# A change to a kernel

A Trainium2 kernel in raw Bass. Each change is traced through the code before it is run; then its result is given, and at the end why.

## The inputs

From the reference program:

~~~python
D_MODEL = 1024
BATCH = 1
SEQ = 512
DEPTH = 2
MIX_WIDTH = D_MODEL
A_WIDTH = MIX_WIDTH // 2
B_WIDTH = MIX_WIDTH - A_WIDTH
A_HEADS = 4
A_V_HEAD = A_WIDTH // A_HEADS
A_QK_HEAD = A_V_HEAD // 2
B_HEAD = 64
B_Q_HEADS = B_WIDTH // B_HEAD
B_KV_HEADS = 2
B_REP = B_Q_HEADS // B_KV_HEADS
GRID_W = 64
ROPE_THETA = 10000.0
NUM_BUCKETS = 32
MAX_DISTANCE = 128
Q_BLOCK = 128
EPS = 1e-6
SPLIT_SIZES = [A_WIDTH, A_WIDTH, A_WIDTH, A_WIDTH,
               B_WIDTH, B_KV_HEADS * B_HEAD, B_KV_HEADS * B_HEAD, B_WIDTH]
IN_COLS = sum(SPLIT_SIZES)
SPLIT_POINTS = [int(v) for v in np.cumsum(SPLIT_SIZES)[:-1]]
N_META = 16
BLOCK = 128
A_HEADS_2 = 8
A_HEAD_DIM = 64
IDX_HEADS = 8
IDX_DIM = 64
TOPK_MAX = 256
N_BUCKETS = 32
B_HEADS = 4
B_QK_DIM = 128
B_V_DIM = 256
ROPE_BASE = 10000.0
C_HEADS = 16
C_HEAD_DIM = 64
D_FF = 2816
CONV_WIDTH = 3
A_Q = A_HEADS_2 * A_HEAD_DIM
A_IQ = IDX_HEADS * IDX_DIM
B_QK = B_HEADS * B_QK_DIM
B_V = B_HEADS * B_V_DIM
EVEN_OUT = A_Q + B_V
def setup_inputs(seed=0):
    out = dict(first_inputs(seed))
    for name, value in second_inputs(seed + 1).items():
        if name != "x":
            out[name + "_2"] = value
    return out
def setup_inputs(seed=0):
    import zlib
    import numpy as np
    out = dict(_drawn_inputs(seed))
    spreads = {}
    factors = {'q_norm_g': 7.156,
     'k_norm_g': 6.982,
     'even_gn_gain_2': 3.692,
     'ffn_conv_b_2': 8.0,
     'rel_bias_2': 3.351}
    for name, (base, spread) in spreads.items():
        noise = np.random.default_rng([zlib.crc32(name.encode()), seed]).standard_normal(out[name].shape)
        drawn = base * np.exp(spread * noise) if base else spread * noise
        out[name] = __import__('jax').numpy.asarray(drawn.astype(out[name].dtype))
    for name, factor in factors.items():
        out[name] = (out[name] * factor).astype(out[name].dtype)
    return out
~~~

## The kernel

This version passes the check below. Parts that the changes do not touch are left out, as marked.

~~~python
import math
from contextlib import ExitStack
import numpy as np
import concourse.bass as bass
from concourse import mybir
F32 = mybir.dt.float32
F32R = mybir.dt.float32r
ACT = mybir.ActivationFunctionType
ALU = mybir.AluOpType
AX = mybir.AxisListType
P = 128
D = 1024
KD = D // P
SEQ = 512
NB1 = SEQ // P
META = 16
TOK = META + SEQ
NB2 = -(-TOK // P)
PAD = NB2 * P
FRONT = 272
EPS = 1e-6
DEPTH = 2
A_HEADS, A_DV, A_DQK = 4, 128, 64
# ... lines 24 to 32 left out
R_HEADS, R_DK, R_DV = 4, 128, 256
# ... lines 34 to 49 left out
        self.sem, self.base = sem, COUNT_START
    def at(self, n):
        return self.base + n
# ... lines 53 to 80 left out
    before = (n[:, None] < n[None, :]).astype(f)
# ... lines 82 to 89 left out
def open_core(nc, ctx, dram):
# ... lines 91 to 96 left out
    def sb(name, shape, dt=F32, side=None, into=ctx):
        tile = into.enter_context(nc.sbuf_tensor(own(name), shape, dt, side=side))
        if -(-4 * math.prod(shape[1:]) // ROW_UNIT) % 2:
            into.enter_context(nc.sbuf_tensor(own("row_pad"), [P, ROW_UNIT // 4], F32, side=side))
        return tile
    def ps(name, shape, into=ctx):
        return into.enter_context(nc.psum_tensor(own(name), shape, F32))
    def count(name):
        counter = Count(ctx.enter_context(nc.semaphore(name)))
        c.counters.append(counter)
        return counter
    c.sb, c.ps, c.count = sb, ps, count
# ... lines 109 to 111 left out
    c.eye, c.may_see, c.rank_mask, c.logit_mask, c.before, c.from_key_on, c.flip = (
        c.square[:, i, :] for i in range(7))
# ... lines 114 to 144 left out
    c.mixed = count("mixed")
# ... lines 146 to 173 left out
    c.first_summed = count("first_summed")
# ... lines 175 to 192 left out
    c.inner_hi = count("inner_hi")
    c.qk_taken = count("qk_taken")
# ... lines 195 to 200 stand in the diff
    c.z_exp = count("z_exp")
    c.z_log = count("z_log")
    c.plus_made = count("plus_made")
    c.plus_hi = count("plus_hi")
    c.plus_lo_dve = count("plus_lo_dve")
    c.plus_lo_pool = count("plus_lo_pool")
    c.rest_ready = count("rest_ready")
    c.stick_made = count("stick_made")
    c.y_hi = count("y_hi")
    c.y_lo = count("y_lo")
# ... lines 211 to 227 left out
        count(name) for name in ("index_keys", "index_added", "rank_step", "bias_first", "bias_next", "bias_rest"))
# ... lines 229 to 232 left out
        count(name) for name in ("tables_landed", "lines_stored", "lines_repeated", "bias_landed"))
# ... lines 234 to 257 left out
        product, seg, i, _ = self.list[g]
# ... lines 259 to 265 left out
        c, product = self.c, self.list[g][0]
# ... lines 267 to 274 left out
        c, product = self.c, self.list[g][0]
# ... lines 276 to 280 left out
        c, product = self.c, self.list[g][0]
# ... lines 282 to 287 left out
        c, product = self.c, self.list[g][0]
# ... lines 289 to 294 left out
def stream(c, pe, bank, times, blocks=4):
# ... lines 296 to 298 left out
    def __init__(self, eng, counter, start=0):
        self.eng, self.counter, self.n = eng, counter, start
# ... lines 301 to 322 left out
def wide_tile(pe, out, weight, w_hi, w_lo, act_hi, act_lo, chunks, split, before_chunk=None, between=None):
    banks = out if isinstance(out, tuple) else joining_banks(out, split)
# ... lines 325 to 334 left out
def row_tile(pe, out, at, u, v, w_hi, w_lo, act_hi, act_lo, chunks, before_chunk=None, between=None):
# ... lines 336 to 351 left out
def product_stage(c, product, acts, split, ring, ahead, solo=False):
# ... lines 353 to 437 left out
def led_product_stage(c, product, src, tokens, gain, split, update=None, side=None, opened=False, total=None, summed=False, held=None,
# ... lines 439 to 448 left out
    SUMS, COLUMNS = 6, 7
# ... lines 450 to 463 left out
    with ExitStack() as stage:
# ... lines 465 to 469 left out
        norm = Rstd(c, stage, lambda k: src[:, k, :], tokens, squares=side.room_for_squares() if side is not None else None, total=total, whole=True,
                    spread=wide if spread is None else spread, side=None if held is None else "right", summed=summed, held=held,
                    tree=update.mix if update is not None else None)
        parts = Parts(c, stage if held is None else held, src, tokens, gain, room=whole, side=None if held is None else "right")
        last_split = first + n_panels - (1 if held is None else 0)
        banks = c.ps("product_banks", [P, 8 if update is None else COLUMNS, 512], stage)
# ... lines 476 to 505 left out
        with nc.Block() as block:
# ... lines 507 to 593 left out
            def _(pe):
# ... lines 595 to 613 left out
                def open_by_chunk():
# ... lines 615 to 618 left out
                    head, behind = ([at for at in opening if (at < in_first) == early] for early in (True, False))
# ... lines 620 to 687 left out
        self.c, self.x, self.mix = c, x, mix
# ... lines 689 to 705 left out
    mix = update.mix
# ... lines 707 to 712 left out
        norm = Rstd(c, stage, lambda k: halves(psum[k % RING], SEQ), SEQ, columns=False, spread=update.spread, last_on_pe=True, shape=two)
# ... lines 714 to 928 left out
def output_stage(c, last):
    nc = c.nc
    out = c.dram["out"]
    RING, UNITS = 6, 2 * NB1
    with ExitStack() as stage:
        rows = [c.sb(f"out_rows{n}", [P, 512], into=stage) for n in range(UNITS)]
        root, rstd = (c.sb(f"out_{what}", [P, NB1], into=stage) for what in ("root", "rstd"))
# ... lines 936 to 985 left out
    at = lambda t, n: t[:, SEQ * n:SEQ * (n + 1)]
# ... lines 987 to 1011 left out
def diff_stage(c, cell, y, sliding, neg_lam, lines, late, parts, norm, spare, heads_turn):
# ... lines 1013 to 1019 left out
    T_COUNT, PASSES = 2, 3 * KD
    N_AT, N_END = 2, 2 + 2 * NB1
    late_0 = panels.tiles_before(columns_late)
    first_half, last_half = range(0, PASSES // 2), range(PASSES // 2, PASSES)
    w_hi, w_lo = panel_view(c.hi[a_side], late), panel_view(c.lo[a_side], late)
    with ExitStack() as stage:
        at = lambda t, n: t[:, wide * n:wide * (n + 1)]
        q_hi, q_lo, k_hi, k_lo = ([at(t, n) for t in (c.hi[b_side], c.lo[b_side])] for n in range(4))
        x = [c.sb(f"logits{j}", [P, wide], into=stage) for j in range(4)]
        weights = spare
# ... lines 1030 to 1035 left out
        mixed = c.ps("mixed", [P, 512], stage)
# ... lines 1037 to 1136 left out
                def mix(n):
                    h, b = units[n]
                    if n == 0:
                        pe.wait_ge(c.dve_took.sem, c.dve_took.at(2))
                    if (h, b) == (2, 0):
                        pe.wait_ge(c.act_took.sem, c.act_took.at(NB1))
                    pe.wait_ge(c.turned_out.sem, c.turned_out.at(n + 1))
                    pe.wait_ge(c.mix_out.sem, c.mix_out.at(n))
                    for t in range(NB1):
                        done = pe.matmul(mixed[:, 0:A_DV], e_turned[n % 2][:, t, :], cell.rows[:, t, AV + A_DV * h:AV + A_DV * (h + 1)],
                                         start=(t == 0), stop=(t == NB1 - 1))
                    done.then_inc(c.mixed.sem, 1)
# ... lines 1149 to 1249 left out
    for counter, n in ((c.staged_hi, 2 * A), (c.staged_lo, 2 * A), (c.scores_ready, 2 * U), (c.logits_made, 2 * U), (c.exp_made, 2 * U),
                       (c.weights_made, U), (c.turned, U), (c.turned_out, U), (c.mixed, U), (c.mix_out, U), (c.dve_step, 2 * U),
                       (c.rows_cleared, 4), (c.dve_took, T_COUNT), (c.act_took, NB1)):
# ... lines 1253 to 1256 left out
    return [("N", t, 0, 256) for t in range(tiles)]
# ... lines 1258 to 1279 left out
    into = Product(c, KD, 256, [Segment(1, columns(weight_in, 0, 256), T_tiles(), spread_into(qk_tile, SEQ)),
                                Segment(3, columns(weight_in, 2048, 256), N_tiles(NB1), scaled_rows_into(rows, start=BQ)),
                                Segment(2, columns(weight_in, 256, 256), T_tiles(), spread_into(lambda p, j: qk_tile(p + 1, j), SEQ)),
                                Segment(2, columns(weight_in, 2816, 256), T_tiles(), spread_into(gate_tile, SEQ)),
                                Segment(1, columns(weight_in, 1024, 256), N_tiles(NB1), scaled_rows_into(rows, start=AV)),
                                Segment(2, columns(weight_in, 1536, 256), N_tiles(NB1), scaled_rows_into(rows, start=AG, func=ACT.Silu))])
# ... lines 1286 to 1308 left out
        self.sums, self.root, self.rstd = (c.sb(f"rope_{what}", [P, NB1, self.HEADS], into=stage) for what in ("sums", "root", "rstd"))
        self.vectors = c.sb("lambda_vectors", [P, 4, A_DQK], into=stage)
        self.product = c.sb("lambda_product", [P, A_DQK], into=stage)
# ... lines 1312 to 1392 left out
        for counter, n in ((c.load_done, 64), (c.rope_squared, NB1), (c.rope_summed, NB1), (c.rope_root, 1), (c.rope_normed, NB1),
                           (c.rope_part, 2 * NB1), (c.rope_made, NB1), (c.dots_made, 2), (c.powers_made, 1), (c.dve_step, 2 + 2 * NB1)):
            counter.base += n
def heads_stage(c, layer, lam_init, cell, y, y_parts, out, out_product, turn):
    nc = c.nc
    H, PAIRS, HALVES = B_HEADS, B_HEADS // 2, (slice(0, B_D), slice(B_D, P))
# ... lines 1399 to 1411 left out
        sums, log, rstd = (c.sb(f"subln_{what}", [P, NB1, A_HEADS], into=stage) for what in ("sums", "log", "rstd"))
        scores = [c.ps(f"heads_scores{j}", [P, SEQ], stage) for j in range(2)]
        logits = [c.ps(f"heads_logits{j}", [P, SEQ], stage) for j in range(2)]
        mixed = [c.ps(f"heads_mixed{j}", [P, SEQ], stage) for j in range(2)]
        banks = ["pair0", "keys", "max0", "max1", "pair1", "max2", "pair2", "max3", "max4", "pair3", "max5", "first0", "max6", "first1",
                 "max7", "first2", "first3"]
        def bank_of(use):
            return turn[banks.index(use) % 2]
# ... lines 1420 to 1470 left out
                def mix(h, t):
                    if t == 0:
                        pe.wait_ge(c.head_out.sem, c.head_out.at(h - 1))
                    pe.wait_ge(c.keys_exp.sem, c.keys_exp.at(NB1 * h + t + 1))
                    first = B_D if h % 2 == 0 else 0
                    done = pe.matmul(mixed[h % 2][:], values[:, t, h // PER_GROUP, first:first + P], e[:, NB1 * (h % 2) + t, :],
                                     start=(t == 0), stop=(t == NB1 - 1))
                    if t == NB1 - 1:
                        done.then_inc(c.head_mixed.sem, 1)
# ... lines 1480 to 1684 left out
    for counter, n in ((c.load_done, 16), (c.head_turned, 1 + PAIRS), (c.head_hi, H), (c.head_lo, H), (c.keys_hi, 2 * B_KV), (c.keys_lo, 2 * B_KV),
                       (c.query_copied, H), (c.head_scored, NB1 * H), (c.max_found, NB1 * H), (c.max_turned, H),
                       (c.max_row, H), (c.keys_scored, NB1 * H), (c.keys_exp, NB1 * H), (c.head_mixed, H), (c.head_inverse, H),
                       (c.act_step, H), (c.gate_scaled, H), (c.head_out, H), (c.y_hi, PAIRS),
                       (c.y_lo, PAIRS - 1), (c.first_squared, NB1), (c.first_summed, NB1), (c.first_log, 2), (c.first_rstd, 1),
                       (c.first_gate, NB1), (c.first_made, A_HEADS), (c.first_turned, A_HEADS), (c.first_hi, A_HEADS), (c.first_lo, A_HEADS)):
# ... lines 1691 to 1726 left out
def selected_stage(c, cell, mask, sliding, columns_bias, values, spare):
    nc = c.nc
    H, HALVES, MAX_ROW = A2_HEADS, (slice(0, 64), slice(64, P)), (64, 0)
# ... lines 1730 to 1753 left out
        def rows_of(h):
            return HALVES[h % 2]
# ... lines 1756 to 1820 left out
                def mix(h, t):
                    if h == 0 and t == 0:
                        pe.wait_ge(c.values_placed.sem, c.values_placed.at(1))
                    if t == 0:
                        pe.wait_ge(c.head_out.sem, c.head_out.at(h - 1))
                    pe.wait_ge(c.keys_exp.sem, c.keys_exp.at(2 * h + 1 + min(t, 1)))
                    k, u, at = seen(t) - t * P, max(t * P, META), 64 * (h % 2)
                    pe.matmul(mixed[h % 2][:, u - META:], values[0:k, t, h // 2, at:at + P],
                              e[h % 2][0:k, Stick.stored(t, u):Stick.stored(t, u) + TOK - u], start=(t == 0), stop=(t == NB2 - 1),
                              skip_group_check=True)
# ... lines 1831 to 2089 left out
def joined_product_stage(c, product, first, rest, parts, split, ahead):
    nc, panels = c.nc, c.panels
    FIRST, REST, RING = 4, 8, 2
# ... lines 2093 to 2173 left out
class IndexSide(Side):
# ... lines 2175 to 2177 left out
    HALVES = (slice(0, 64), slice(64, P))
# ... lines 2179 to 2274 left out
    def add_unit(self, dve, n):
# ... lines 2276 to 2278 left out
        if h == 0:
            u, weight = b * P, self.cell.iw[:, b, 0:1]
# ... lines 2281 to 2321 left out
    def pool(self, pool):
        c = self.c
        last = [c.zeroed, 2]
# ... lines 2325 to 2332 left out
        def query_low(h):
            rows, slot = self.HALVES[h % 2], self.query[h % 4]
# ... lines 2335 to 2387 left out
def retention_stage(c, rows, y, next_panel):
# ... lines 2389 to 2392 left out
    scale = (1.0, float(np.float32(R_DK ** -0.5)))
    with ExitStack() as stage:
        used = 1 - next_panel % 2
        slot = [t[:, PAD * n:PAD * (n + 1)] for t in (c.hi[used], c.lo[used]) for n in range(3)]
# ... lines 2397 to 2403 left out
        root, rstd, shift = ([c.sb(f"group_{name}{j}", [P, NB2], into=stage) for j in range(2)] for name in ("root", "rstd", "shift"))
        turn = c.ps("ret_turn", [P, 1024], stage)
        scores = [c.ps(f"ret_scores{j}", [P, 1024], stage) for j in range(2)]
        mixed = [c.ps(f"ret_mixed{j}", [P, 512], stage) for j in range(2)]
        def result(h, b):
            return rows[:, b, R_DV * h:R_DV * (h + 1)]
# ... lines 2410 to 2413 left out
        with nc.Block() as block:
# ... lines 2415 to 2419 left out
            def _(pe):
# ... lines 2421 to 2442 left out
                def mix(h, b):
                    n = NB2 * h + b
                    pe.wait_ge(c.logits_made.sem, c.logits_made.at(NB2 * h + b + 1))
                    pe.wait_ge(c.mix_out.sem, c.mix_out.at(n - 1))
                    for t in range(b + 1):
                        at = offset[t] + (b - t) * P
                        done = pe.matmul(mixed[n % 2][:, 0:R_DV], decayed[h % 2][:, at:at + P],
                                         rows[:, t, RV + R_DV * h:RV + R_DV * (h + 1)], start=(t == 0), stop=(t == b))
                    done.then_inc(c.mixed.sem, 1)
# ... lines 2452 to 2635 left out
class Stick:
# ... lines 2637 to 2639 left out
    BANK = 432
    WIDE = 512 + 2 * BANK
    FIRST = 912
# ... lines 2643 to 2651 left out
    def banks(psum, part):
        return psum[:, 0, 0:512] if part == 0 else psum[:, 1:3, 0:Stick.BANK]
    @staticmethod
    def of(tile, part):
        return tile[:, 0:512] if part == 0 else tile[:, 512:Stick.WIDE].rearrange("p (b n) -> p b n", b=2)
# ... lines 2657 to 2663 left out
def odd_tiles(first):
    tiles, taken = [], {"H": 0, "N": 0}
    for group in range(S_HEADS // 4):
        for third, m in ODD_ORDER:
            kind = "N" if third == 2 else "H"
# ... lines 2669 to 2673 left out
def odd_stage(c, into, q, taken, ahead):
    nc, panels = c.nc, c.panels
    first = into.first
    tile_0 = panels.tiles_before(first)
    starts = block_starts(TOK)
# ... lines 2679 to 2692 stand in the diff
        return [tiles[n] for n in PLAN.get((h, slot), ())]
    def panel_behind(h):
        group, m = divmod(h + 2, GROUP)
        if m == 3 or not (0, 1) <= (group, m) <= (H // GROUP - 1, 1):
            return None
        return first + 3 * group + 2 + m
    def panel_free(panel):
        return max(tile.n for tile in tiles if tile.panel == panel - 2) + 1
    with ExitStack() as stage:
        parts, norm = ahead.parts, ahead.norm
# ... lines 2703 to 2713 stand in the diff
        keys_all = c.sb("stick_keys_all", [P, P], F32R, into=stage)
        keys_under = c.sb("stick_keys_under", [P, P], F32R, into=stage)
        never = c.sb("stick_never", [P, P], F32R, into=stage)
        never_last = c.sb("stick_never_last", [P, META], F32R, into=stage)
        allowed = c.sb("stick_allowed", [P, META], into=stage)
        z = [c.ps(f"stick_z{j}", [P, 3, 512], stage) for j in range(2)]
# ... lines 2720 to 2726 stand in the diff
                return lead_banks[tile.n % len(lead_banks)]
            return mixed if tile.n < PER_GROUP and tile.n % 2 == 0 else product
        HALVES = (slice(0, 64), slice(64, P))
# ... lines 2730 to 2736 stand in the diff
            return q[n][rows, 2 * tile.group + tile.j, :]
        def wait_tile(eng, tile):
# ... lines 2739 to 2746 stand in the diff
                for g in range(first, first + 3 * H // GROUP):
                    panels.load(sp, g + 2)
            @block.scalar
            def _(act):
# ... lines 2751 to 2758 stand in the diff
                            done = act.activation(queries_of(tile, n, rows), taken_of(tile)[rows, :], ACT.Copy)
                        done.then_inc(c.qk_hi.sem, 1)
                def take_all(h, slot):
                    for tile in tiles_in(h, slot):
                        take(tile)
# ... lines 2764 to 2766 left out
                def key_high(h):
                    if h >= H:
                        return
                    (keys,) = (tile for tile in tiles if (tile.kind, tile.group, tile.j, tile.half) == ("K", h // GROUP, (h // 2) % 2, 1))
                    act.wait_ge(c.qk_taken.sem, c.qk_taken.at(keys.taken_before + 1))
                    act.wait_ge(c.z_ready.sem, c.z_ready.at(2 * (h - 1)))
                    for rows in (HALVES[h % 2], HALVES[1 - h % 2]):
# ... lines 2774 to 2781 stand in the diff
                panels.hi(act, first + 1)
                norm.act_inverse(act, sums, sums[:, 1528:1536])
                act.preload_act_table_set("natural_log_exp_and_others")
                act.activation(eye[:], c.eye, ACT.Copy).then_inc(c.stick_constants.sem, 1)
                act.activation(keys_on[:], c.from_key_on, ACT.Copy, scale=-8.0).then_inc(c.stick_constants.sem, 1)
                act.activation(keys_all[:], c.ones[:], ACT.Copy, scale=-8.0).then_inc(c.stick_constants.sem, 1)
                act.wait_ge(c.rstd_ready.sem, c.rstd_ready.at(1))
                for n in range(LEAD):
                    take(tiles[n])
                    if n == 3:
                        key_high(0)
# ... lines 2793 to 2826 stand in the diff
                                dve.wait_ge(c.qk_lo.sem, c.qk_lo.at(2 * (2 * tile.group + tile.j)))
                            elif tile.kind == "K" and tile.group > 1:
                                dve.wait_ge(c.k_low.sem, c.k_low.at(GROUP * (tile.group - 2) + 2 * tile.j + 2))
                        at = token_half(tile.half)
                        dve.tensor_tensor(taken_of(tile)[:, at], bank_of(tile)[:, 0:at.stop - at.start], norm.spread[:, at],
                                          ALU.mult).then_inc(c.qk_taken.sem, 1)
                def take_all(h, slot):
# ... lines 2834 to 2843 stand in the diff
                chain = Chain(dve, c.dve_step)
                chain.step(dve.tensor_scalar(allowed[:], c.before[:, P - META:P], c.before[:, P - META:P - META + 1], None,
                                             ALU.subtract))
                dve.tensor_scalar(never_last[:], allowed[:], 1.0, -NEVER, ALU.subtract, ALU.mult).then_inc(c.stick_constants.sem, 1)
                dve.tensor_scalar(keys_under[:], c.from_key_on, 1.0, 8.0, ALU.subtract, ALU.mult).then_inc(c.stick_constants.sem, 1)
                panels.lo(dve, first + 1)
                dve.wait_ge(c.rstd_ready.sem, c.rstd_ready.at(1))
                for n in range(LEAD):
# ... lines 2852 to 2864 stand in the diff
                        dve.wait_ge(c.plus_lo_pool.sem, c.plus_lo_pool.at(new))
                        dve.wait_ge(c.plus_lo_dve.sem, c.plus_lo_dve.at(new))
                        for part in range(2):
                            dve.wait_ge(c.z_ready.sem, c.z_ready.at(2 * new + part + 1))
# ... lines 2869 to 2874 stand in the diff
                            done = dve.scalar_tensor_tensor(out=Stick.of(x, part), in0=Stick.banks(z[new % 2], part), scalar=0.125,
                                                            in1=Stick.of(x, part), op0=ALU.mult, op1=ALU.max)
                            if part == 0:
                                done.then_inc(c.plus_made.sem, 1)
                            else:
                                chain.step(done)
                        for t in (3, 2, 1):
                            to, by = (Stick.stored(b, (t + 1) * P) for b in (t, t + 1))
                            n = TOK - (t + 1) * P
                            done = dve.tensor_tensor(x[:, to:to + n], x[:, to:to + n], x[:, by:by + n], ALU.add)
                            if t > 1:
                                chain.step(done)
                            else:
                                done.then_inc(c.plus_made.sem, 1)
# ... lines 2889 to 2895 stand in the diff
            @block.gpsimd
            def _(pool):
                last = [c.zeroed, 2]
                def after_last(counter, n):
                    pool.wait_ge(last[0].sem, last[0].at(last[1]))
                    last[:] = counter, n
                def low(tile):
                    if tile.kind == "Q" and tile.half == 1:
                        m = 2 * tile.group + tile.j
                        pool.wait_ge(c.qk_hi.sem, c.qk_hi.at(m + 1))
                        for n, rows in enumerate(HALVES):
                            after_last(c.qk_lo, 2 * m + n + 1)
                            pool.tensor_tensor(queries_of(tile, n, HALVES[1 - n]), taken_of(tile)[rows, :],
                                               queries_of(tile, n, rows).bitcast(F32), ALU.subtract).then_inc(c.qk_lo.sem, 1)
                def key_low(h):
                    if h < H:
# ... lines 2912 to 2914 left out
                        pool.tensor_tensor(k_low[h % 2][rows, :], key_of(h), k_twice[h % 2][rows, :].bitcast(F32),
                                           ALU.subtract).then_inc(c.k_low.sem, 1)
# ... lines 2917 to 2923 left out
                        key_low(0)
                        key_low(1)
# ... lines 2926 to 2932 stand in the diff
                    if new < H:
                        pool.wait_ge(c.plus_hi.sem, c.plus_hi.at(2 * new + 2))
                        after_last(c.plus_lo_pool, new + 1)
                        pool.tensor_tensor(Stick.of(plus_lo[new % 2], 1), Stick.of(soft, 1),
                                           Stick.of(plus_hi[new % 2], 1).bitcast(F32), ALU.subtract).then_inc(c.plus_lo_pool.sem, 1)
            @block.tensor
            def _(pe):
                split, last = [], [None]
                def wait_taken(tile):
                    took = c.v_taken if tile.kind == "N" else c.qk_taken
                    pe.wait_ge(took.sem, took.at(tile.taken_before + 1))
                def run_all(h, slot):
                    for tile in tiles_in(h, slot):
                        run(tile)
                def run(tile):
# ... lines 2948 to 2955 left out
                    for chunk in range(KD):
                        if tile.n == 0 and chunk >= AHEAD:
                            parts.wait(pe, chunk)
                        for x, (w, a) in enumerate(((w_hi, parts.hi), (w_hi, parts.lo), (w_lo, parts.hi))):
                            begin, end = chunk == 0 and x == 0, chunk == KD - 1 and x == 2
                            if tile.kind == "N":
                                at = starts[tile.j]
                                done = pe.matmul(out[:, 0:256], a[:, chunk, at:at + P], w[:, chunk, :], start=begin, stop=end,
                                                 skip_group_check=True)
# ... lines 2965 to 2969 left out
                def score(h):
# ... lines 2971 to 2975 left out
                    pe.wait_ge(c.qk_lo.sem, c.qk_lo.at(h + 1))
# ... lines 2977 to 2983 stand in the diff
                                out = z[h % 2][:, bank, place % 512:place % 512 + n]
                                keys = slice(starts[t], starts[t] + P)
                                for part_of in (k_twice, k_low):
                                    pe.matmul(out, part_of[h % 2][:, keys], q[h % 2][:, at, u:u + n], start=not started,
                                              stop=False, skip_group_check=True)
# ... lines 2989 to 2992 left out
                        done.then_inc(c.z_ready.sem, 1)
                def add_up(h, part):
                    if part == 0:
                        pe.wait_ge(c.plus_lo_dve.sem, c.plus_lo_dve.at(h + 1))
                        pe.wait_ge(c.plus_lo_pool.sem, c.plus_lo_pool.at(h + 1))
                    for bank in ((0,), (1, 2))[part]:
                        for t, u, n, place in Stick.PIECES[bank]:
                            out = z[h % 2][:, bank, place % 512:place % 512 + n]
                            for by in (t, t + 1):
# ... lines 3002 to 3006 left out
                                for x in (plus_hi, plus_lo):
                                    done = pe.matmul(out[:, v_0 - u:n], (keys_on if by == t else later)[:],
                                                     x[h % 2][:, at:at + u + n - v_0], start=False, stop=(x is plus_lo),
# ... lines 3010 to 3046 stand in the diff
    c.dve_step.base += 1 + 3 * H
    c.stick_constants.base += 6
    c.v_taken.base += 5 * H // GROUP
    c.qk_taken.base += 8 * H // GROUP
    c.qk_hi.base += 2 * H // GROUP
    c.qk_lo.base += H
# ... lines 3053 to 3062 stand in the diff
    with ExitStack() as layer:
        q = [c.sb(f"q_{part}", [P, KD, TOK], F32R, into=layer) for part in ("hi", "lo")]
        odd_stage(c, into, q, taken, ahead)
# ... lines 3066 to 3085 left out
class Rstd:
# ... lines 3087 to 3113 left out
    def dve_tree(self, dve):
# ... lines 3115 to 3117 left out
        for n, half in enumerate((4, 2, 1)):
# ... lines 3119 to 3122 left out
            dve.tensor_tensor(out, a, b, ALU.add).then_inc(c.paired.sem, 1)
            if extra:
                a, b = self.extra_squares[:, 0:half, :], self.extra_squares[:, half:2 * half, :]
                out = a if half > 1 else self.total[:, 0:extra].rearrange("p (k n) -> p k n", k=1)
                dve.tensor_tensor(out, a, b, ALU.add).then_inc(c.paired.sem, 1)
    def pool_add(self, pool, k):
# ... lines 3129 to 3132 left out
        else:
            pool.wait_ge(c.sum_added.sem, c.sum_added.at(self.pending + k))
            pool.tensor_tensor(total, total, self.squares[k % 2], ALU.add).then_inc(c.sum_added.sem, 1)
    def pe_sums(self, pe, sums, columns=None):
# ... lines 3137 to 3152 left out
        if self.columns:
            for t, u in enumerate(self.starts):
                for square, start, stop in parts:
                    done = pe.matmul(columns[:, t:t + 1], square[:, u:u + P], c.ones[:, 0:1], start=start, stop=stop,
                                     skip_group_check=True)
# ... lines 3158 to 3180 left out
class Parts:
# ... lines 3182 to 3184 left out
    def act_hi(self, act, k):
        c = self.c
        act.activation(self.hi[:, k, 0:self.tokens], self.src[:, k, :], ACT.Copy,
                       scale=c.gains[:, self.gain, k:k + 1]).then_inc(c.norm_hi.sem, 1)
# ... lines 3189 to 3240 left out
def ffn_layer(c, layer, products, own, ahead=None, last=None):
# ... lines 3242 to 3252 left out
    def taken(psum, split):
# ... lines 3254 to 3415 left out
def two_blocks(nc, dram):
    with ExitStack() as ctx:
# ... lines 3418 to 3436 left out
        with ExitStack() as layer:
            taken = c.sb("q_taken", [P, TOK], into=layer)
# ... lines 3439 to 3442 left out
        with ExitStack() as end:
            last = LastNorm(c, end)
# ... lines 3445 to 3465 left out
~~~

## The check

Each version is built for the chip and then run in the instruction-level simulator with its race detector on. The run must end, and the outputs must be finite and agree with the reference within bounds. A version can fail by a data race, a semaphore race, a deadlock, NaN or inf, wrong values, a read of memory that it has not written, or a refusal by the build. The simulator fills memory that was never written with NaN and refuses most reads of bytes that still belong to an earlier tile. The race detector takes semaphore waits and drains, with what follows from them, as order. Queue order serves between TensorE's matmuls and transposes, except in the row-tile case below; on another engine it does not order a compute instruction's write after an earlier compute instruction's read, whatever the distance. It also counts as data races, when nothing orders them, two engines on one PSUM bank and 32-partition quadrant, reads included; two matmuls from different row tiles of one tiling mode into one bank and quadrant; and two Pool instructions in which different Q7 cores both read or both write the same 16 partitions, the cores being counted from each operand's start partition. A wait on an engine's compute instruction covers its earlier compute instructions. Most reads of SBUF or PSUM bytes last written under another tensor's name are refused, padding included.

## Change 1, to the kernel above

~~~diff
--- before.py
+++ after.py
@@ -195,6 +195,9 @@
     c.qk_hi = count("qk_hi")
     c.qk_lo = count("qk_lo")
     c.v_taken = count("v_taken")
+    c.first_half, c.first_sum = count("first_half"), count("first_sum")
+    c.v_hi, c.y_half, c.y_sum = count("v_hi"), count("y_half"), count("y_sum")
+    c.stick_hi, c.stick_lo = count("stick_hi"), count("stick_lo")
     c.stick_constants = count("stick_constants")
     c.z_ready = count("z_ready")
     c.z_bounded = count("z_bounded")
@@ -2679,14 +2682,14 @@
     tiles = odd_tiles(first)
     H, GROUP, PER_GROUP = S_HEADS, 4, 13
     LEAD = 6
-    AFTER_FIRST, AFTER_REST, AFTER_MIX, AFTER_SCORE = range(4)
-    PLAN = {(-2, AFTER_SCORE): (6,), (-1, AFTER_SCORE): (7, 8),
-            (0, AFTER_FIRST): (9,), (0, AFTER_REST): (10,), (0, AFTER_MIX): (11,), (0, AFTER_SCORE): (12,)}
+    AFTER_FIRST, AFTER_REST, AFTER_SCORE, AFTER_MIX = range(4)
+    PLAN = {(-2, AFTER_MIX): (6,), (-1, AFTER_MIX): (7, 8),
+            (0, AFTER_FIRST): (9,), (0, AFTER_REST): (10,), (0, AFTER_SCORE): (11,), (0, AFTER_MIX): (12,)}
     for group in range(1, H // GROUP):
         n = PER_GROUP * group
         for h in range(GROUP * group - 3, GROUP * group + 1):
-            for slot in (AFTER_FIRST, AFTER_REST, AFTER_MIX, AFTER_SCORE):
-                if slot != AFTER_REST or h == GROUP * group - 3:
+            for slot in (AFTER_FIRST, AFTER_REST, AFTER_SCORE, AFTER_MIX):
+                if slot != AFTER_SCORE or h == GROUP * group - 3:
                     PLAN[h, slot] = (n,)
                     n += 1
     def tiles_in(h, slot):
@@ -2703,11 +2706,10 @@
         norm.spread = c.sb("rstd_spread", [P, TOK], into=stage)
         k = c.sb("k", [P, 4, TOK], into=stage)
         k_twice, k_low = ([c.sb(f"{name}{n}", [P, TOK], F32R, into=stage) for n in range(2)] for name in ("k_twice", "k_low"))
-        v = [c.sb(f"v{j}", [P, NB2, 256], into=stage) for j in range(2)]
+        v = [c.sb(f"v{j}", [P, NB2, GROUP, P], F32R, into=stage) for j in range(2)]
         soft = c.sb("soft", [P, Stick.WIDE], into=stage)
         plus_hi = [c.sb(f"plus_hi{j}", [P, Stick.WIDE], F32R, into=stage) for j in range(2)]
         plus_lo = [c.sb(f"plus_lo{j}", [P, Stick.WIDE], F32R, into=stage) for j in range(2)]
-        weight = [c.sb(f"stick{j}", [P, Stick.WIDE], into=stage) for j in range(2)]
         norm.squares = [soft[:, 0:TOK], soft[:, TOK:2 * TOK]]
         eye = c.sb("stick_eye", [P, P], F32R, into=stage)
         keys_on = c.sb("stick_keys_on", [P, P], F32R, into=stage)
@@ -2720,7 +2722,8 @@
         mixed = c.ps("stick_mixed", [P, 512], stage)
         product = c.ps("product", [P, 512], stage)
         sums = z[0][:].rearrange("p b n -> p (b n)")
-        first_queries = product[:, 384:512].rearrange("p (a n) -> p a n", a=KD)
+        first_heads = (product[:, FRONT:FRONT + KD * META], product[:, FRONT + KD * META:512])
+        first_summed = k[:, 1, 0:KD * META]
         lead_banks = [product[:], mixed[:], *(z[1][:, n, :] for n in range(3))]
         def bank_of(tile):
             if tile.n < LEAD:
@@ -2730,7 +2733,7 @@
         def taken_of(tile):
             if tile.kind == "K":
                 return k[:, 2 * (tile.group % 2) + tile.j, :]
-            return weight[1][:, 0:TOK] if (tile.group, tile.j) == (0, 1) else taken
+            return k[:, 3, :] if (tile.group, tile.j) == (0, 1) else taken
         def key_of(h):
             return k[HALVES[h % 2], (h // 2) % 4, :]
         def queries_of(tile, n, rows):
@@ -2739,8 +2742,28 @@
             eng.wait_ge(c.product_ready.sem, COUNT_START + tile_0 + tile.n + 1)
         def rows_of(h):
             return slice(64 * (h % 2), 64 * (h % 2) + 64)
+        def other_rows_of(h):
+            return rows_of(h + 1)
+        def first_of(h):
+            return z[0][:, 0, 0:META] if h == H - 1 else first_heads[h % 2][:, META * (h // 2):META * (h // 2 + 1)]
+        def first_sums_of(h):
+            return first_summed[rows_of(h), 0:KD * META if h % 2 == 0 else (KD - 1) * META]
         def y_of(part, h):
             return q[part][rows_of(h), h // 2, META:TOK]
+        def mixed_behind(h):
+            return 0 <= h < H - 2 and h % GROUP == 0
+        def mixed_at_once(h):
+            return 0 <= h < H - 2 and h % GROUP > 0
+        def value_of(part, tile):
+            return v[tile.group % 2][:, tile.j, :, 64 * part:64 * part + 64]
+        def summed_of(h):
+            return k[rows_of(h), 2 * ((h // GROUP) % 2), 0:SEQ]
+        def weight_of(h, part):
+            return Stick.banks(z[h % 2], part)
+        def weight_hi_of(h, part):
+            return Stick.of(plus_hi[h % 2], part)
+        def weight_lo_of(h, part):
+            return Stick.of(plus_lo[h % 2], part)
         with nc.Block() as block:
             @block.sync
             def _(sp):
@@ -2751,8 +2774,8 @@
                 def take(tile):
                     if tile.kind == "N":
                         wait_tile(act, tile)
-                        act.activation(v[tile.group % 2][:, tile.j, :], bank_of(tile)[:, 0:256], ACT.Copy,
-                                       scale=norm.rstd[:, tile.j:tile.j + 1]).then_inc(c.v_taken.sem, 1)
+                        act.activation(value_of(0, tile), bank_of(tile)[:, 0:256].rearrange("p (h n) -> p h n", h=GROUP), ACT.Copy,
+                                       scale=norm.rstd[:, tile.j:tile.j + 1]).then_inc(c.v_hi.sem, 1)
                     elif tile.kind == "Q" and tile.half == 1:
                         act.wait_ge(c.qk_taken.sem, c.qk_taken.at(tile.taken_before + 1))
                         for n, rows in enumerate(HALVES):
@@ -2774,8 +2797,18 @@
                         act.activation(k_twice[h % 2][rows, :], key_of(h), ACT.Copy).then_inc(c.k_twice.sem, 1)
                 def last_exp(h, part):
                     act.wait_ge(c.rest_ready.sem, c.rest_ready.at(2 * h + part + 1))
-                    act.activation(Stick.of(weight[h % 2], part), Stick.banks(z[h % 2], part), ACT.Exp,
-                                   scale=0.125).then_inc(c.stick_made.sem, 1)
+                    act.activation(weight_of(h, part), weight_of(h, part), ACT.Exp, scale=0.125).then_inc(c.stick_made.sem, 1)
+                    act.wait_ge(c.stick_made.sem, c.stick_made.at(2 * h + part + 1))
+                    act.activation(weight_hi_of(h, part), weight_of(h, part), ACT.Copy).then_inc(c.stick_hi.sem, 1)
+                def half_result(h):
+                    act.wait_ge(c.mixed.sem, c.mixed.at(h + 1))
+                    act.activation(summed_of(h), mixed[other_rows_of(h), :], ACT.Copy).then_inc(c.y_half.sem, 1)
+                def half_first():
+                    for h in (0, 1):
+                        act.activation(first_sums_of(h), first_heads[h][other_rows_of(h), :], ACT.Copy).then_inc(c.first_half.sem, 1)
+                def half_last():
+                    act.activation(first_summed[rows_of(H - 1), (KD - 1) * META:KD * META], first_of(H - 1)[other_rows_of(H - 1), :],
+                                   ACT.Copy).then_inc(c.first_half.sem, 1)
                 for chunk in range(AHEAD, KD):
                     parts.act_hi(act, chunk)
                     norm.act_square(act, chunk)
@@ -2793,34 +2826,52 @@
                         key_high(1)
                 panel_high(first + 2)
                 for h in range(-2, H):
+                    if mixed_behind(h - 1):
+                        half_result(h - 1)
                     if h >= 0:
                         last_exp(h, 0)
                     take_all(h, AFTER_FIRST)
                     if h >= 0:
                         key_high(h + 2)
+                    if h == H - 1:
+                        half_result(H - 2)
+                        half_first()
+                    if h >= 0:
                         last_exp(h, 1)
                     take_all(h, AFTER_REST)
-                    take_all(h, AFTER_MIX)
                     new = h + 2
                     if new < H:
                         x = soft
                         for part in range(2):
                             act.wait_ge(c.z_bounded.sem, c.z_bounded.at(2 * new + part + 1))
                             act.activation(Stick.of(x, part), Stick.of(x, part), ACT.Exp).then_inc(c.z_exp.sem, 1)
+                    take_all(h, AFTER_SCORE)
+                    if new < H:
                         for part in range(2):
                             act.wait_ge(c.z_exp.sem, c.z_exp.at(2 * new + part + 1))
                             act.activation(Stick.of(x, part), Stick.of(x, part), ACT.Ln, bias=c.ones[:, 0:1]).then_inc(c.z_log.sem, 1)
-                    take_all(h, AFTER_SCORE)
+                    take_all(h, AFTER_MIX)
                     if panel_behind(h) is not None:
                         panel_high(panel_behind(h))
                     if new < H:
                         for part in range(2):
                             act.wait_ge(c.plus_made.sem, c.plus_made.at(2 * new + part + 1))
+                            if new >= 2:
+                                act.wait_ge(c.mixed.sem, c.mixed.at(new - 1))
                             act.activation(Stick.of(plus_hi[new % 2], part), Stick.of(x, part), ACT.Copy).then_inc(c.plus_hi.sem, 1)
+                    if mixed_at_once(h):
+                        half_result(h)
+                half_result(H - 1)
+                half_last()
             @block.vector
             def _(dve):
                 def take(tile):
-                    if tile.kind != "N":
+                    if tile.kind == "N":
+                        dve.wait_ge(c.v_hi.sem, c.v_hi.at(tile.taken_before + 1))
+                        dve.scalar_tensor_tensor(out=value_of(1, tile), in0=bank_of(tile)[:, 0:256].rearrange("p (h n) -> p h n", h=GROUP),
+                                                 scalar=norm.rstd[:, tile.j:tile.j + 1], in1=value_of(0, tile).bitcast(F32),
+                                                 op0=ALU.mult, op1=ALU.subtract).then_inc(c.v_taken.sem, 1)
+                    else:
                         wait_tile(dve, tile)
                         if tile.half == 0:
                             if tile.kind == "Q" and tile.group:
@@ -2834,10 +2885,17 @@
                     for tile in tiles_in(h, slot):
                         take(tile)
                 def result(h):
-                    dve.wait_ge(c.mixed.sem, c.mixed.at(h + 1))
-                    dve.tensor_copy(y_of(0, h), mixed[rows_of(h), :]).then_inc(c.y_hi.sem, 1)
+                    y = summed_of(h)
+                    dve.wait_ge(c.y_half.sem, c.y_half.at(h + 1))
+                    dve.tensor_tensor(y, mixed[rows_of(h), :], y, ALU.add).then_inc(c.y_sum.sem, 1)
+                    dve.wait_ge(c.y_sum.sem, c.y_sum.at(h + 1))
+                    dve.tensor_copy(y_of(0, h), y).then_inc(c.y_hi.sem, 1)
                     dve.wait_ge(c.y_hi.sem, c.y_hi.at(h + 1))
-                    dve.tensor_tensor(y_of(1, h), mixed[rows_of(h), :], y_of(0, h).bitcast(F32), ALU.subtract).then_inc(c.y_lo.sem, 1)
+                    dve.tensor_tensor(y_of(1, h), y, y_of(0, h).bitcast(F32), ALU.subtract).then_inc(c.y_lo.sem, 1)
+                def weight_low(h, part):
+                    dve.wait_ge(c.stick_hi.sem, c.stick_hi.at(2 * h + part + 1))
+                    dve.tensor_tensor(weight_lo_of(h, part), weight_of(h, part), weight_hi_of(h, part).bitcast(F32),
+                                      ALU.subtract).then_inc(c.stick_lo.sem, 1)
                 for chunk in range(AHEAD, KD):
                     parts.dve_lo(dve, chunk)
                 dve.tensor_scalar(never[:], c.before, 1.0, -NEVER, ALU.subtract, ALU.mult).then_inc(c.stick_constants.sem, 1)
@@ -2852,13 +2910,22 @@
                     take(tiles[n])
                 panels.lo(dve, first + 2)
                 for h in range(-2, H):
+                    if mixed_behind(h - 1):
+                        result(h - 1)
+                    if h >= 0:
+                        weight_low(h, 0)
                     take_all(h, AFTER_FIRST)
+                    if h == H - 1:
+                        result(H - 2)
+                        dve.wait_ge(c.first_half.sem, c.first_half.at(2))
+                        for n in (0, 1):
+                            dve.tensor_tensor(first_sums_of(n), first_heads[n][rows_of(n), :], first_sums_of(n),
+                                              ALU.add).then_inc(c.first_sum.sem, 1)
+                    if h >= 0:
+                        weight_low(h, 1)
                     if h > -2 and panel_behind(h - 1) is not None:
                         panels.lo(dve, panel_behind(h - 1))
                     take_all(h, AFTER_REST)
-                    if h >= 1:
-                        result(h - 1)
-                    take_all(h, AFTER_MIX)
                     new = h + 2
                     if new < H:
                         x = soft
@@ -2869,6 +2936,7 @@
                             dve.tensor_scalar(Stick.of(x, part), Stick.banks(z[new % 2], part), 0.125, 40.0, ALU.mult,
                                               ALU.min).then_inc(c.z_bounded.sem, 1)
                     take_all(h, AFTER_SCORE)
+                    take_all(h, AFTER_MIX)
                     if new < H:
                         for part in range(2):
                             dve.wait_ge(c.z_log.sem, c.z_log.at(2 * new + part + 1))
@@ -2889,7 +2957,14 @@
                         dve.wait_ge(c.plus_hi.sem, c.plus_hi.at(2 * new + 1))
                         dve.tensor_tensor(Stick.of(plus_lo[new % 2], 0), Stick.of(x, 0), Stick.of(plus_hi[new % 2], 0).bitcast(F32),
                                           ALU.subtract).then_inc(c.plus_lo_dve.sem, 1)
+                    if mixed_at_once(h):
+                        result(h)
                 result(H - 1)
+                last = first_summed[rows_of(H - 1), (KD - 1) * META:KD * META]
+                first_queries = first_summed.rearrange("p (a n) -> p a n", a=KD)
+                dve.wait_ge(c.first_half.sem, c.first_half.at(3))
+                dve.tensor_tensor(last, first_of(H - 1)[rows_of(H - 1), :], last, ALU.add).then_inc(c.first_sum.sem, 1)
+                dve.wait_ge(c.first_sum.sem, c.first_sum.at(3))
                 dve.tensor_copy(q[0][:, :, 0:META], first_queries).then_inc(c.y_hi.sem, 1)
                 dve.wait_ge(c.y_hi.sem, c.y_hi.at(H + 1))
                 dve.tensor_tensor(q[1][:, :, 0:META], first_queries, q[0][:, :, 0:META].bitcast(F32), ALU.subtract)
@@ -2926,7 +3001,7 @@
                 for h in range(-2, H):
                     if h >= 0:
                         key_low(h + 2)
-                    for slot in (AFTER_FIRST, AFTER_REST, AFTER_MIX, AFTER_SCORE):
+                    for slot in (AFTER_FIRST, AFTER_REST, AFTER_SCORE, AFTER_MIX):
                         for tile in tiles_in(h, slot):
                             low(tile)
                     new = h + 2
@@ -2977,7 +3052,7 @@
                     pe.wait_ge(c.k_twice.sem, c.k_twice.at(2 * h + 2))
                     pe.wait_ge(c.k_low.sem, c.k_low.at(h + 1))
                     for part in range(2):
-                        pe.wait_ge(c.stick_made.sem, c.stick_made.at(2 * (h - 2) + part + 1))
+                        pe.wait_ge(c.stick_lo.sem, c.stick_lo.at(2 * (h - 2) + part + 1))
                         for bank in ((0,), (1, 2))[part]:
                             started = False
                             for t, u, n, place in Stick.PIECES[bank]:
@@ -3010,37 +3085,44 @@
                                                      skip_group_check=True)
                     done.then_inc(c.rest_ready.sem, 1)
                 def mix(h):
-                    pe.wait_ge(c.stick_made.sem, c.stick_made.at(2 * h + 2))
+                    pe.wait_ge(c.stick_lo.sem, c.stick_lo.at(2 * h + 2))
                     pe.wait_ge(c.v_taken.sem, c.v_taken.at(NB2 * (h // GROUP + 1)))
-                    pe.wait_ge(c.y_lo.sem, c.y_lo.at(h - 1))
-                    value = v[(h // GROUP) % 2]
-                    head = slice(64 * (h % GROUP), 64 * (h % GROUP) + 64)
+                    pe.wait_ge(c.y_sum.sem, c.y_sum.at(h))
+                    value = v[(h // GROUP) % 2][:, :, h % GROUP, :]
+                    weights = plus_hi[h % 2], plus_lo[h % 2]
                     for t in BLOCKS2:
                         u = max(t * P, META)
                         at = Stick.stored(t, u)
-                        pe.matmul(mixed[rows_of(h), u - META:], value[:, t, head], weight[h % 2][:, at:at + TOK - u],
-                                  start=(t == 0), stop=(t == NB2 - 1), skip_group_check=True)
+                        for n, x in enumerate(weights):
+                            pe.matmul(mixed[:, u - META:], value[:, t, :], x[:, at:at + TOK - u],
+                                      start=(t == 0 and n == 0), stop=(t == NB2 - 1 and n == 1), skip_group_check=True)
                     wait_taken(last[0])
-                    pe.matmul(first_queries[rows_of(h), h // 2, :], value[:, 0, head], weight[h % 2][:, Stick.FIRST:Stick.FIRST + META],
-                              start=False, stop=True, skip_group_check=True).then_inc(c.mixed.sem, 1)
+                    for n, x in enumerate(weights):
+                        done = pe.matmul(first_of(h), value[:, 0, :], x[:, Stick.FIRST:Stick.FIRST + META],
+                                         start=(h == H - 1 and n == 0), stop=(h == H - 1 and n == 1), skip_group_check=True)
+                    done.then_inc(c.mixed.sem, 1)
                 for n in range(LEAD):
                     if n == 2:
                         norm.pe_sums(pe, sums, sums[:, 1528:1536])
                     run(tiles[n])
                 pe.wait_ge(c.stick_constants.sem, c.stick_constants.at(6))
                 for h in range(-2, H):
+                    if mixed_behind(h - 1):
+                        mix(h - 1)
                     if h >= 0:
                         add_up(h, 0)
                     run_all(h, AFTER_FIRST)
+                    if h == H - 1:
+                        mix(H - 2)
                     if h >= 0:
                         add_up(h, 1)
                     run_all(h, AFTER_REST)
-                    if h >= 1:
-                        mix(h - 1)
-                    run_all(h, AFTER_MIX)
                     if h + 2 < H:
                         score(h + 2)
                     run_all(h, AFTER_SCORE)
+                    if mixed_at_once(h):
+                        mix(h)
+                    run_all(h, AFTER_MIX)
                 mix(H - 1)
         norm.close()
         parts.close()
@@ -3053,10 +3135,13 @@
     c.zeroed.base += 2
     c.k_twice.base += 2 * H
     c.k_low.base += H
-    for counter in (c.z_ready, c.z_bounded, c.z_exp, c.z_log, c.plus_made, c.plus_hi, c.rest_ready, c.stick_made):
+    for counter in (c.z_ready, c.z_bounded, c.z_exp, c.z_log, c.plus_made, c.plus_hi, c.rest_ready, c.stick_made, c.stick_hi, c.stick_lo):
         counter.base += 2 * H
-    for counter in (c.plus_lo_dve, c.plus_lo_pool, c.mixed, c.y_lo):
+    for counter in (c.plus_lo_dve, c.plus_lo_pool, c.mixed, c.y_lo, c.y_half, c.y_sum):
         counter.base += H
+    c.v_hi.base += 5 * H // GROUP
+    c.first_half.base += 3
+    c.first_sum.base += 3
     c.y_hi.base += H + 1
 def odd_layer(c, products, taken, ahead, ahead_stage):
     into, out = products
~~~

### Trace

1. The hunks, in order.
 - New semaphores: `first_half`, `first_sum`, `v_hi`, `y_half`, `y_sum`, `stick_hi`, `stick_lo`.
 - `PLAN`: slot order becomes FIRST, REST, SCORE, MIX; group 0 has 9, 10, 11, 12 at h=0.
 - Tiles: `v` becomes F32R [P,5,4,128]; `weight` goes.
 - Aliases: `first_heads` in `product` columns 272:400 and 400:512; `first_summed` in `k[:,1]`; Q(0,1) is taken into `k[:,3]`.
 - Helpers: `summed_of` in k slots 0 and 2; weights in z (exp), `plus_hi`, `plus_lo`.
 - ScalarE: in-place exp, hi copy, half results, a `mixed` wait before `plus_hi`.
 - VectorE: v low part, `weight_low`, a three-step `result`, the first-query sums.
 - Pool: slot order. PE: `score` waits `stick_lo`; `mix` is 128 wide and moves. Bases follow.

2. Space. `weight` frees 2·1376·4 = 11008 bytes per partition. `v` grows by 2·5120 = 10240. Net use falls.

3. Arithmetic of `mix`. `value_of(0)` fills columns 0:64 and `value_of(1)` 64:128 of each head, so one matmul puts hi·w in partitions 0:64 and lo·w in 64:128. The `weights` loop adds both weight parts. `half_result` copies `mixed[other_rows_of(h), :]` into `rows_of(h)` and `result` adds `mixed[rows_of(h), :]`. All four products are present. VectorE takes at most one PSUM input in each new op, which the Trainium skill's PSUM page allows.

4. `first_of` columns. Even h: 272+16·(h//2), last 384:400. Odd h to 13: 400 to 512. h=15 uses `z[0][:,0,0:16]`. A tile is at most 272 wide, so it misses them. With `start=False`, does the hi matmul meet clear bits? The skill says a starting matmul clears the bank's bits but not data over the quadrants it writes. Product tiles start with 128 output partitions, and no other matmul writes those columns before its head. So hi overwrites, lo adds, and later tiles leave the data. Head 15 uses its own `start`; z[0] bank 0 was last read by `weight_low(14,0)`, covered by `stick_lo.at(32)`.

5. Overwriting `plus_hi`/`plus_lo` with weights. Part 0 is written after `rest_ready` 2h+1, while `add_up(h,1)` is still to run. Does that read part 0? `plus_made` for part 0 is signalled before the adds for t=3,2,1, and the 512-wide block t=0 fills it; `FIRST`=912 is in part 1. Blocks t and t+1 feed output t, so part 1 outputs read part 1. Low parts were finished before `add_up(h,0)` by its two waits. Clean on the printed lines; `stored` and `PIECES` are left out.

6. z in place. Exp writes z; `stick_made` is waited before the hi copy, `stick_hi` before VectorE, and PE's next `score` waits `stick_lo` of that part. VectorE may read bank 0 while ScalarE or PE is in banks 1 and 2: different banks. Blocks of 400, 272, 144, 16 and the first 16 total 848 of 864 columns, so 16 may be padding. Could repeated exp grow there? If refilled at each score, no; if set once to zero, x→exp(x/8) settles near 1.15. What fills it is left out.

7. Deadlock over the new wait `c.mixed.at(new - 1)`, which needs mix(h) in iteration h.
 - h=1: PE does score(3), tile 15, mix(1), tile 16. mix(1) needs `stick_lo.at(4)`, sent before VectorE's REST, and `y_sum.at(1)`, sent by result(0) at the start of iteration 1. ScalarE then passes.
 - h=4: ScalarE waits for mix(4) in iteration 4, while PE issues it at the start of 5. It needs `v_taken.at(10)`; tile 25 is taken in MIX, before the wait. `y_sum.at(4)` came from result(3) at the end of iteration 3. Nothing needs ScalarE further.
 - h=13: mix(13) needs result(12), at the start of 13.
 - h=15: mix(14) follows `add_up(15,0)`, and ScalarE, VectorE and PE agree on the order.

8. Group 0 runs tile 11 after score(2), where it formerly ran before. Are all Q and K tiles of group 0 at index 10 or less? `key_high(2)` sits after FIRST, so K(0,1) is at most 9. `panel_high(first + 2)` after the lead waits for the first panel's tiles, and `panel_high(first+3)` at h=-1 for the second's, so these two panels must end early. If thirds map to panels in order, both H kinds end in time and 11, 12 are N. `ODD_ORDER` and the panel map are left out; nothing printed contradicts it.

9. mix(0) writes `mixed` right after tile 12, which used that bank (even, below 13); `wait_taken(last[0])` comes after those matmuls. Under step 8 tile 12 is N, and `v_taken.at(5)` is VectorE's read after ScalarE's `v_hi`, so both readers are finished. Later mixes wait `y_sum.at(h)`, which follows both readers of the earlier head. `product` is guarded by `wait_taken`.

10. k reuse.
 - Q(0,1) in `k[:,3]`: K(1,1) overwrites it with no explicit wait for group 1. Only tiles 13 and 14 precede VectorE's wait on z_ready for head 3, which follows `qk_lo.at(4)`. Group 1's K(1,1) must come after K(1,0) or at least at relative index 2, as `key_high(0)` is called at n==3. Closed to that extent.
 - `summed_of`: head 4g writes its own key's rows, already read since score waited `k_twice` and `k_low`. Head h+2 rewrites head h's rows: mix(h+2) waits `y_sum.at(h+2)`, a VectorE instruction after head h's low read.
 - K of group g+2 starts at h=4g+5, after result(4g+4), whose `y_hi` wait covers the low read of 4g+3.

11. Other reuse. `plus_hi` for h+2 waits mix(h); `plus_lo` follows it through `plus_hi`. `v` of group g+2 follows ScalarE's wait for mix(4g+3). result(h) writes q rows of the pair's other head; VectorE saw z_ready of h+1 in iteration h-1.

12. End. After mix(14) PE leaves `product`; ScalarE copies both halves, then VectorE waits `first_half.at(2)`. The odd region gets 112 columns and head 15 the last 16, so `first_queries` is fully written. `first_sum.at(3)` covers all three. Bases: `first_half` 3, `first_sum` 3, `v_hi` 20, `y_half` and `y_sum` 16, `stick_hi` and `stick_lo` 32. All match.

13. Forecast: a pass. The riskiest new access is the ScalarE write of weights and next sums into `plus_hi`, closed by the `rest_ready` wait and `act.wait_ge(c.mixed.sem, c.mixed.at(new - 1))`. The remaining doubt is the hidden tile order of steps 8 to 10, which would show as a deadlock or race.

Verdict before the run: it passes the check (chance of passing: 77 in 100).

### Result

The version passed the check. It also gave the right result on a Trainium2 chip.

## Why change 1 passed

A near version failed with a data race:

~~~text
PsumBankConflict: PSUM bank conflict (core 0): DVE READ(product) and the earlier Activation READ(product) both use PSUM bank 7, partitions 0-31, and nothing orders them: the earlier instruction is Activation instruction #1234 and engine DVE is only synchronized with Activation instructions through #1233.
Prior Instruction I-18196 : ACT Activation out=[dt.float32@k_set+135696:[[2112, 64], [1, 112]]] in=[dt.float32@product_set+400:[[512, 64], [1, 112]], 0, 1, 0] func=ActivationFunctionType.Copy  update:S[first_half]++1
[cut]
~~~

From that version to this one:

~~~diff
--- before.py
+++ after.py
@@ -2918,6 +2918,6 @@
                     if h == H - 1:
                         result(H - 2)
+                        dve.wait_ge(c.first_half.sem, c.first_half.at(2))
                         for n in (0, 1):
-                            dve.wait_ge(c.first_half.sem, c.first_half.at(n + 1))
                             dve.tensor_tensor(first_sums_of(n), first_heads[n][rows_of(n), :], first_sums_of(n),
                                               ALU.add).then_inc(c.first_sum.sem, 1)
~~~

The place where it could most easily break is the sum of the first queries in iteration `h == H - 1`. `half_first` issues two ScalarE copies: partitions 64-127 of columns 272:400 of `product`, then partitions 0-63 of columns 400:512. VectorE's first add reads partitions 0-63 of columns 272:400. The columns differ from the second copy's, but bank and quadrants are the same, and the check counts read against read. The Trainium skill's PSUM page gives the same rule for the chip.

`dve.wait_ge(c.first_half.sem, c.first_half.at(2))` before the loop makes both copies finish first. PE is clear too: `mix(14)` is its last writer of `product`, and ScalarE waits for it in `half_result(H - 2)`.

The near version waited `c.first_half.at(n + 1)` inside the loop, so trip 0 needed only the first copy. The message's ScalarE read, `product_set+400`, 64 partitions by 112 columns, is the second copy; VectorE was synchronized only through #1233 and that copy is #1234. The VectorE read is trip 0's: it is the only one of the two that touches partitions 0-31, and trip 1 waited for both copies. Neither instruction used data that the other wrote; only the bank called for an order. The passing version also ran right on the chip; the near version on the chip is not run.

The trace in hindsight. The forecast was right. Step 12 decided it: "then VectorE waits `first_half.at(2)`" is the wait that the near version lacked before its first add. It was read there as data order; step 12 never asked which partitions of the bank ScalarE's second copy and VectorE's first add share. Step 13 named `plus_hi` as riskiest, a different place. Steps 5, 6, 8, 9 and 10 leaned on left-out lines (`stored`, `PIECES`, the padding of z, `ODD_ORDER`, the panel map). The pass settles, for the simulator, that the tile order neither deadlocks nor races and that the padding brings no NaN.

To carry over. When a change lets ScalarE and VectorE each read half of two regions in one PSUM bank, compare bank and 32-partition quadrant, not columns, and make the wait cover the last read of the other engine rather than the one whose data is needed.
